# A change to a kernel

A Trainium2 kernel in raw Bass. Each change is traced through the code before it is run; then its result is given, and at the end why.

## The inputs

From the reference program:

~~~python
D_MODEL = 1024
BATCH = 1
SEQ = 256
DEPTH = 1
GRID_W = 64
CTX_LEN = 256
HG_HEADS = 4
HG_DK = 128
HG_DV = 128
GLA_HEADS = 4
GLA_DK = 64
GLA_DV = 128
GLA_GATE_RANK = 16
GLA_GATE_NORM = 16.0
HG_KW = HG_HEADS * HG_DK
HG_VW = HG_HEADS * HG_DV
GLA_KW = GLA_HEADS * GLA_DK
GLA_VW = GLA_HEADS * GLA_DV
D_MIX = HG_VW + GLA_VW
CHUNK = 64
PEER_HEADS = 8
PEER_NKEYS = 128
PEER_EXPERTS = PEER_NKEYS * PEER_NKEYS
PEER_DQ = 256
PEER_TOPK = 16
PEER_BLOCK = 128
ALPHA = (2.0 * DEPTH) ** 0.25
BETA = (8.0 * DEPTH) ** -0.25
EPS = 1e-6
LB_FLOOR = 1e-30
IN_SPLITS = (HG_KW, HG_KW, HG_KW, HG_VW, HG_VW, GLA_KW, GLA_KW, GLA_VW, GLA_VW, GLA_GATE_RANK, GLA_GATE_RANK)
D_IN = sum(IN_SPLITS)
IN_SPLIT_POINTS = [int(p) for p in np.cumsum(IN_SPLITS)[:-1]]
DEPTH_2 = 2
Q_BLOCK = 128
D_MIX_2 = D_MODEL
LRU_WIDTH = D_MIX_2 // 2
LRU_BLOCKS = 8
LRU_BLOCK_W = LRU_WIDTH // LRU_BLOCKS
CONV_W = 4
RG_C = 8.0
ATTN_WIDTH = D_MIX_2 - LRU_WIDTH
DIFF_HEADS = 4
DIFF_DH = DIFF_VDIM // 2
def setup_inputs(seed=0):
    out = dict(first_inputs(seed))
    for name, value in second_inputs(seed + 1).items():
        if name != "x":
            out[name + "_2"] = value
    return out
def setup_inputs(seed=0):
    import zlib
    import numpy as np
    out = dict(_drawn_inputs(seed))
    spreads = {}
    factors = {'ctx': 3.005,
     'c_ctx': 3.117,
     'b_ada': 3.127,
     'b_gk': 8.0,
     'hg_norm': 8.0,
     'gla_norm': 8.0,
     'ln1_g_2': 3.965,
     'ln2_g_2': 2.983,
     'gate_a_b_2': 8.0,
     'gate_x_b_2': 8.0,
     'lam_q1_2': 8.0,
     'lam_k1_2': 4.793,
     'lam_k2_2': 3.232,
     'subln_g_2': 8.0,
     'final_g_2': 2.889}
    for name, (base, spread) in spreads.items():
        noise = np.random.default_rng([zlib.crc32(name.encode()), seed]).standard_normal(out[name].shape)
        drawn = base * np.exp(spread * noise) if base else spread * noise
        out[name] = __import__('jax').numpy.asarray(drawn.astype(out[name].dtype))
    for name, factor in factors.items():
        out[name] = (out[name] * factor).astype(out[name].dtype)
    return out
~~~

## The kernel

This version passes the check below. Parts that the changes do not touch are left out, as marked.

~~~python
import math
from contextlib import ExitStack
import numpy as np
import concourse.bass as bass
from concourse import mybir
F32 = mybir.dt.float32
F32R = mybir.dt.float32r
I32 = mybir.dt.int32
U32 = mybir.dt.uint32
ALU = mybir.AluOpType
ACT = mybir.ActivationFunctionType
AX = mybir.AxisListType
P = 128
D = 1024
C = D // P
N = 256
# ... lines 17 to 53 left out
    at, out = 0, {}
# ... lines 55 to 62 left out
        self.sem = sem
        self.base = 0
    def at(self, k):
        return self.base + k
    def passed(self, k):
        self.base += k
class Steps:
    def __init__(self, eng, count, start=0):
        self.eng, self.count, self.k, self.start = eng, count, 0, start
# ... lines 72 to 77 left out
        self.nc, self.ctx = nc, ctx
# ... lines 79 to 87 left out
    def sb(self, ctx, name, shape, dt=F32):
        return ctx.enter_context(self.nc.sbuf_tensor(name, shape, dt))
    def count(self, name):
        if name not in self.counts:
            self.counts[name] = self.spare.pop() if self.spare else Count(self.ctx.enter_context(self.nc.semaphore(name)))
        return self.counts[name]
# ... lines 94 to 97 left out
        for count, k in reached:
# ... lines 99 to 139 left out
class Split:
    def __init__(self, core, ctx, name, source, n):
        self.source = source
        self.high, self.low = (core.sb(ctx, f"{name}_{part}", [P, C, n], F32R) for part in ("high", "low"))
        self.made = False
class Halver:
    def __init__(self, core, ctx, name):
        self.core = core
        self.tile_hi, self.tile_lo = (core.sb(ctx, f"{name}_tile_{part}", [P, 2, C, P], F32R) for part in ("high", "low"))
# ... lines 149 to 154 left out
        core, u = self.core, place % U
# ... lines 156 to 159 left out
    def lower(self, dve, place, i):
        core, slot = self.core, self.core.slot[place % U]
        if not isinstance(i, int) or place + 4 * i >= 2:
# ... lines 163 to 167 left out
        core, nc, skip = self.core, self.core.nc, not (opens and closes)
# ... lines 169 to 189 left out
    def passed(self, tiles, split_moving):
        self.hi_ready.passed(tiles)
        self.hi_used.passed(tiles + 2)
        self.lo_ready.passed(tiles + 2)
        self.moving_split.passed(C if split_moving else 0)
        self.low_split.passed(C if split_moving else 0)
# ... lines 196 to 315 left out
    shifted.passed(sum(C for g in groups if g[3] is not None))
def kernel_program(nc, a):
    with ExitStack() as ctx:
        core = Core(nc, ctx)
        vec = core.sb(ctx, "vec", [P, NVEC])
        const = core.sb(ctx, "const", [P, 4, P])
        core.avg = core.sb(ctx, "avg", [P, P])
        core.avg_head = core.sb(ctx, "avg_head", [P, P])
        core.zeros = core.sb(ctx, "zeros", [P, P])
        core.vcols = lambda name: vec[:, COLS[name][0]:COLS[name][0] + COLS[name][1]]
        core.col = lambda name, j: vec[:, COLS[name][0] + j:COLS[name][0] + j + 1]
        core.ident = const[:, 0, :]
        core.rot = const[:, 1, :]
        core.iota = const[:, 2, :]
        core.before = const[:, 3, :]
        core.x1 = core.sb(ctx, "x1", [P, C, N])
        core.mod = core.sb(ctx, "mod", [P, 48, 2])
        core.mod2 = core.sb(ctx, "mod2", [P, DEPTH_2 * 48, 1])
        core.c2s = core.sb(ctx, "c2s", [P, C, 1])
        core.gain = core.sb(ctx, "gain", [P, DEPTH_2, 2, C])
        core.rate = core.sb(ctx, "lru_rate", [P, DEPTH_2, 2, 4])
        first_mixer(core, a, vec, const)
        retrieval(core, a)
        core.h = core.sb(ctx, "h", [P, C, N])
# ... lines 340 to 348 left out
def front(core, ctx, a, vec, const):
# ... lines 350 to 356 left out
    def at(name, kb, shape, dt=F32):
        return nc.alloc_sbuf_tensor_at(name, shape, dt, offset=arena + int(kb * KB))
# ... lines 359 to 402 left out
    met = (((0, 0), (0, 1), (1, 0)), ((0, 1), (0, 0), (1, 1)))
# ... lines 404 to 448 left out
    with nc.Block() as block:
# ... lines 450 to 495 left out
        def _(act):
# ... lines 497 to 529 left out
            def empty(n):
# ... lines 531 to 534 left out
                elif w < 10:
# ... lines 536 to 539 left out
                elif w < 12:
                    j = 4 + w - 10
                    ins = nc.scalar.activation(as_grid(q[:, j:j + 1, :]), swap_grid(bank[:, NC:L].rearrange("p (o n) -> p o n", o=1)), ACT.Copy, scale=0.125)
                elif w < 16:
                    ins = nc.scalar.activation(q[:, w - 12, :], bank[:, 0:N], ACT.Copy)
                elif w < 24:
# ... lines 546 to 550 left out
            def factor(l):
                hh = 1 << l
                for k, (f, side, sign) in enumerate(((df, 1, 1.0), (df, 0, -1.0), (db, 0, 1.0), (db, 1, -1.0))):
# ... lines 554 to 556 left out
                    v = halves(flat(f), hh)[:, :, side, :]
# ... lines 558 to 674 left out
        def _(dve):
# ... lines 676 to 733 left out
            def sides(l):
# ... lines 735 to 737 left out
                for out, src, f, side in ((ql, flat(q), df, 1), (ql, flat(q), db, 0), (kl, kf, df, 0), (kl, kb, db, 1)):
                    nc.vector.tensor_tensor(halves(flat(out), hh)[:, :, side, :], halves(src, hh)[:, :, side, :],
                                            halves(flat(f), hh)[:, :, side, :], ALU.mult).then_inc(sided.sem, 1)
# ... lines 741 to 1110 left out
class CentredParts:
    def __init__(self, core, ctx_sb, name, x, out, gain, shift, banks):
        self.core, self.x, self.out, self.gain, self.shift = core, x, out, gain, shift
        self.mean, self.var = (b[:, 0:N] for b in banks)
        self.xc, self.sq = ctx_sb(f"{name}_centred", [P, C, N]), ctx_sb(f"{name}_squares", [P, C, N])
        self.std, self.rstd = (ctx_sb(f"{name}_{part}", [P, N]) for part in ("std", "rstd"))
        self.mean_ready, self.centred, self.squared, self.var_ready, self.std_ready, self.inverted, self.scaled, self.shifted = (
            core.count(f"{name}_{part}") for part in ("mean_ready", "centre_done", "square_done", "var_done", "std_done", "inverse_done", "scale_done", "shift_done"))
# ... lines 1119 to 1149 left out
    def passed(self):
        for count, k in ((self.mean_ready, 1), (self.centred, C), (self.squared, C), (self.var_ready, 1), (self.std_ready, 1), (self.inverted, 1),
                         (self.scaled, C), (self.shifted, C)):
            count.passed(k)
def mixer_output(core, a, mix, h, within):
# ... lines 1155 to 1201 left out
            act.wait_ge(loaded.sem, loaded.at(16))
            for t in range(C):
                nc.scalar.activation(xl[:, t, :], xl[:, t, :], ACT.Copy, scale=ALPHA).then_inc(doubled.sem, 1)
            one.scalar(act)
            two.scalar(act)
        @block.vector
        def _(dve):
            for t in range(C):
                dve.wait_ge(doubled.sem, doubled.at(t + 1))
                dve.wait_ge(used.sem, used.at(t + 1))
                nc.vector.scalar_tensor_tensor(pre[:, t, :], core.bank[t % 4][:, 0:N], core.mod[:, 16 + t, 0:1], xl[:, t, :], ALU.mult, ALU.add)\
                    .then_inc(added.sem, 1)
            dve.wait_ge(used.sem, used.at(C))
            one.vector(dve)
            dve.wait_ge(one.shifted.sem, one.shifted.at(C))
            two.vector(dve)
    for count, k in ((loaded, 16), (late_loaded, 16 * (C - U)), (doubled, C), (used, C), (added, C)):
        count.passed(k)
    for u in range(U):
        core.landed[u].passed(16)
    one.passed()
    two.passed()
    core.release("residual_loaded", "late_out_loaded", "residual_scaled", "residual_gated",
                 *(f"{name}_{part}" for name in ("norm_residual", "norm_modulated") for part in (
                     "mean_ready", "centre_done", "square_done", "var_done", "std_done", "inverse_done", "scale_done", "shift_done")))
EARLY_IN_CHOICE = 28
EARLY_IN_SPREAD = 12
EARLY = EARLY_IN_CHOICE + EARLY_IN_SPREAD
STAGES = 3
def retrieval(core, a):
    nc = core.nc
    early = nc.dram_tensor("early_activations", [P, EARLY * N], F32, kind="Internal").ap()
    with ExitStack() as ctx:
        sb = lambda name, shape, dt=F32: core.sb(ctx, name, shape, dt)
        with ExitStack() as cg:
            side = core.sb(cg, "picked_or_ada", [P, D])
            picked = side[:, 0:3 * N].rearrange("p (j n) -> p j n", j=3)
            split = Split(core, cg, "h", None, N)
            at = nc.sbuf_base
            weights = core.sb(cg, "weights", [P, N, P])
            def within(kb, name, shape, dt=F32):
                return nc.alloc_sbuf_tensor_at(name, shape, dt, offset=at + int(kb * 1024))
            with ExitStack() as c1:
                h = split.source = core.sb(c1, "h_whole", [P, C, N])
                stage = core.sb(c1, "early_stage", [P, STAGES, N])
                mixer_output(core, a, core.x1, h, within)
                qt = within(16, "qt", [P, 16, N])
                def to_q(dve, t, u):
                    return nc.vector.tensor_copy(qt[:, bass.ds(t, 1), :], core.bank[u][:, 0:N].rearrange("p (o n) -> p o n", o=1))
                with ExitStack() as c2:
# ... lines 1252 to 1261 stand in the diff
def choose(core, a, h, qt, picked, stage, early, within):
    nc = core.nc
    keys = within(32, "keys", [P, 2, P])
    places = iter([33, 73])
    at, names = 0, {}
    sets = []
    for tt in range(2):
        at = next(places)
        names = {}
        for name, shape, dt in (("s", [P, 16, P], F32), ("s_rest", [P, 16, P], F32), ("v", [P, HEADS, 2, TOPK], F32), ("vi", [P, HEADS, 2, TOPK], U32),
                                ("vif", [P, HEADS, 2, TOPK], F32), ("cand", [P, HEADS, 10, 8], F32), ("cand_rest", [P, HEADS, 10, 8], F32),
                                ("top", [P, HEADS, TOPK], F32), ("pos", [P, HEADS, TOPK], U32), ("rc", [P, 2, HEADS, TOPK], U32),
                                ("rcf", [P, 2, HEADS * TOPK], F32), ("last_row", [P, HEADS * TOPK], F32), ("abf", [P, 2, HEADS * TOPK], F32),
                                ("hit", [P, HEADS * TOPK, TOPK], F32), ("out", [P, 3, HEADS, TOPK], F32), ("tot", [P, HEADS], F32)):
            names[name] = within(at, f"{name}_{tt}", shape, dt)
            at += max(0.25, math.prod(shape[1:]) * 4 / 1024)
        sets.append(names)
    loaded, scored, own, expd, ready, turned, kept, scores_kept = (
        core.count(x) for x in ("keys_loaded", "keys_scored", "choose_vector_steps", "choice_exp", "choice_ready",
                                "choice_turned", "choice_kept", "scores_kept"))
    used, geled = core.tiles_used, core.count("early_gelu")
    stored = [core.count(f"early_stored_{k}") for k in range(STAGES)]
    TE = EARLY_IN_CHOICE
    EXP_AFTER = (8, 22)
    TURN_AFTER = 14
    with nc.Block() as block:
        @block.sync
        def _(sp):
            def store(n):
                sp.wait_ge(geled.sem, geled.at(n + 1))
                sp.dma_start(early[:, n * N:n * N + N], stage[:, n % STAGES, :]).then_inc(stored[n % STAGES].sem, 16)
            sp.dma_start(keys[:], a["keys"]).then_inc(loaded.sem, 16)
            sp.wait_ge(loaded.sem, loaded.at(16))
            for n in range(TE):
                sp.wait_ge(used.sem, used.at(n + 1))
                if n + 4 < TE + 3:
                    core.load_tile(sp, n % U, a["peer_u"][n + 4])
                else:
                    core.load_tile(sp, n % U, a["peer_v"][3])
                store(n)
        @block.tensor
        def _(pe):
            def scores(tt):
                for g in range(4):
                    for j in range(4):
                        t = 4 * g + j
                        last = nc.tensor.matmul(core.bank[4 * (1 - tt) + g][:, j * P:j * P + P], qt[:, t, tt * P:tt * P + P], keys[:, t % 2, :],
                                                start=True, stop=True)
                    last.then_inc(scored.sem, 1)
            def dot(n):
# ... lines 1312 to 1335 left out
        def _(dve):
# ... lines 1337 to 1365 left out
                nc.vector.tensor_tensor(out[:, 2], top[:], top[:, :, 0:1].broadcast_to([P, HEADS, TOPK]), ALU.subtract).then_inc(ready.sem, 1)
                steps.then(nc.vector.tensor_copy(rcf[:], rc[:].rearrange("p w h k -> p w (h k)")))
                row, place = rcf[:, 0, :], rcf[:, 1, :]
                nc.vector.scalar_tensor_tensor(last_row[:], row, 9.0, place, ALU.is_equal, ALU.mult)
                nc.vector.tensor_scalar(abf[:, 0, :], row, 1.0, 0.0, ALU.subtract, ALU.max)
                steps.then(nc.vector.tensor_scalar(abf[:, 1, :], row, 1.0, 8.0, ALU.is_equal, ALU.mult))
                nc.vector.tensor_tensor(abf[:, 0, :], abf[:, 0, :], last_row[:], ALU.add)
                steps.then(nc.vector.tensor_tensor(abf[:, 1, :], abf[:, 1, :], place, ALU.add))
                steps.then(nc.vector.tensor_tensor(abf[:, 1, :], abf[:, 1, :], last_row[:], ALU.subtract))
                for w in range(2):
                    steps.then(nc.vector.tensor_tensor(hit[:], abf[:, w, :].rearrange("p (m o) -> p m o", o=1).broadcast_to([P, HEADS * TOPK, TOPK]),
                                                       core.iota[:, 0:TOPK].rearrange("p (o n) -> p o n", o=1).broadcast_to([P, HEADS * TOPK, TOPK]),
                                                       ALU.is_equal))
                    h4 = hit[:].rearrange("p (h k) n -> p h k n", k=TOPK)
                    steps.then(nc.vector.tensor_tensor(h4, h4, vif[:, :, w:w + 1, :].broadcast_to([P, HEADS, TOPK, TOPK]), ALU.mult))
                    steps.then(nc.vector.tensor_reduce(out[:, w].rearrange("p h k -> p (h k)"), hit[:], AX.X, ALU.add))
                dve.wait_ge(expd.sem, expd.at(tt + 1))
                steps.then(nc.vector.tensor_reduce(tot[:], out[:, 2], AX.X, ALU.add))
                steps.then(nc.vector.reciprocal(tot[:], tot[:]))
                nc.vector.tensor_tensor(out[:, 2], out[:, 2], tot[:].rearrange("p (h o) -> p h o", o=1).broadcast_to([P, HEADS, TOPK]), ALU.mult)\
                    .then_inc(ready.sem, 1)
            for tt in range(2):
                pick(tt, **{name: t for name, t in sets[tt].items()})
            for tt in range(2):
                dve.wait_ge(turned.sem, turned.at(tt + 1))
                nc.vector.tensor_copy(picked[:, :, tt * P:tt * P + P], core.bank[tt][:, 0:3 * P].rearrange("p (j n) -> p j n", n=P))\
                    .then_inc(kept.sem, 1)
            n_own.append(steps.k)
        @block.scalar
        def _(act):
            for tt in range(2):
                for g in range(4):
                    act.wait_ge(scored.sem, scored.at(4 * tt + g + 1))
                    nc.scalar.activation(sets[tt]["s"][:, 4 * g:4 * g + 4, :], core.bank[4 * (1 - tt) + g][:, :].rearrange("p (j n) -> p j n", n=P), ACT.Copy)\
                        .then_inc(scores_kept.sem, 1)
            nc.scalar.activation(core.x1[:], core.x1[:], ACT.Copy, scale=ALPHA)
            for n in range(TE):
                act.wait_ge(used.sem, used.at(n + 1))
                if n >= STAGES:
                    act.wait_ge(stored[n % STAGES].sem, stored[n % STAGES].at(16 * (n // STAGES)))
                nc.scalar.activation(stage[:, n % STAGES, :], early_bank(core, n), ACT.Gelu_apprx_tanh).then_inc(geled.sem, 1)
                if n in EXP_AFTER:
                    tt = EXP_AFTER.index(n)
                    act.wait_ge(ready.sem, ready.at(2 * tt + 1))
                    out = sets[tt]["out"]
                    nc.scalar.activation(out[:, 2], out[:, 2], ACT.Exp).then_inc(expd.sem, 1)
    loaded.passed(16)
    for count, k in ((scored, 8), (own, n_own.pop()), (scores_kept, 8), (expd, 2), (ready, 4), (turned, 2), (kept, 2), (used, TE), (geled, TE)):
        count.passed(k)
    for u in range(U):
        core.landed[u].passed(16 * (TE // U))
# ... lines 1417 to 1423 stand in the diff
    G = 16
    R = EARLY_IN_SPREAD // STAGES
    one_a = core.sb(ctx, "one_a", [P, W, B, P])
    one_b = core.sb(ctx, "one_b", [P, W, B, P])
# ... lines 1428 to 1433 stand in the diff
    def first_keys(t0):
        return picked[:, 0:1, bass.ds(t0, B)].rearrange("p o b -> p b o").broadcast_to([P, B, P])
    with nc.Block() as block:
        @block.sync
        def _(sp):
            def store(i, r):
                sp.wait_ge(geled.sem, geled.at(r + 1) + i * STAGES)
                sp.dma_start(early[:, bass.ds(i * (STAGES * N) + (EARLY_IN_CHOICE + r) * N, N)], stage[:, r, :]).then_inc(stored[r].sem, 16)
            with sp.Fori(0, R - 1) as i:
                for r in range(STAGES):
# ... lines 1444 to 1449 stand in the diff
                store(R - 1, r)
        @block.vector
        def _(dve):
            dve.sem_inc(made.sem, W)
            with dve.Fori(0, R) as i:
                for k in range(G):
                    w, t0 = k % W, i * (G * B) + k * B
                    dve.wait_ge(made.sem, made.at(k + 1) + i * G)
                    nc.vector.tensor_tensor(one_a[:, w], iota_b, first_keys(t0), ALU.is_equal).then_inc(marked.sem, 1)
                    for j in range(B):
                        nc.vector.tensor_scalar(one_b[:, w, j, :], core.iota, picked[:, 1, bass.ds(t0 + j, 1)],
                                                picked[:, 2, bass.ds(t0 + j, 1)], ALU.is_equal, ALU.mult).then_inc(marked.sem, 1)
        @block.scalar
        def _(act):
            def gelu(i, r):
                act.wait_ge(used.sem, used.at(r + 1) + i * STAGES)
                act.wait_ge(stored[r].sem, stored[r].at(0) + i * 16)
                nc.scalar.activation(stage[:, r, :], core.bank[4 + r][:, 0:N], ACT.Gelu_apprx_tanh).then_inc(geled.sem, 1)
            with act.Fori(0, R) as i:
                for k in range(G):
                    act.wait_ge(made.sem, made.at(W + k + 1) + i * G)
                    nc.scalar.activation(weights[:, bass.ds(i * (G * B) + k * B, B), :], core.bank[k % W][:, :].rearrange("p (b n) -> p b n", n=P),
                                         ACT.Copy).then_inc(kept.sem, 1)
                    if k in (5, 11, 15):
                        gelu(i, (5, 11, 15).index(k))
        @block.tensor
        def _(pe):
            def dot_part(i, m):
                r, c = m // C, m % C
                if c == 0:
                    pe.wait_ge(core.landed[r].sem, core.landed[r].at(16) + i * 16)
                    pe.wait_ge(geled.sem, geled.at(r + 1 - STAGES) + i * STAGES)
                last = nc.tensor.matmul(core.bank[4 + r][:, 0:N], core.slot[r][:, c, :], h[:, c, :], start=(c == 0), stop=(c == C - 1))
                if c == C - 1:
                    last.then_inc(used.sem, 1)
            pe.sem_inc(kept.sem, W)
            with pe.Fori(0, R) as i:
                for k in range(G):
                    w = k % W
                    pe.wait_ge(marked.sem, marked.at((B + 1) * (k + 1)) + i * marks)
                    pe.wait_ge(kept.sem, kept.at(k + 1) + i * G)
                    for j in range(B):
                        last = nc.tensor.matmul(core.bank[w][:, j * P:j * P + P], one_b[:, w, j, :], one_a[:, w, j, :], start=True, stop=True)
                    last.then_inc(made.sem, 1)
                    for m in range(STAGES * C):
                        if m * G // (STAGES * C) == k:
                            dot_part(i, m)
    for c, k in ((marked, marks * R), (made, W + G * R), (kept, W + G * R), (used, EARLY_IN_SPREAD), (geled, EARLY_IN_SPREAD)):
        c.passed(k)
    for r in range(STAGES):
        core.landed[r].passed(16 * R)
        stored[r].passed(16 * R)
def idle_products(core, bank, n):
    for i in range(n):
        core.nc.tensor.matmul(core.bank[bank][:, :].rearrange("p (o n) -> p o n", o=4), core.zeros[:],
                              core.zeros[:].rearrange("p (o n) -> p o n", o=1).broadcast_to([P, 4, P]), start=True, stop=True)
def zero_banks(core, pe, banks):
    for b in banks:
        core.nc.tensor.matmul(core.bank[b][:, 0:1], core.zeros[:], core.zeros[:, 0:1], start=True, stop=False, skip_group_check=True)
def experts(core, ctx, a, weights, split, side, early):
    nc = core.nc
    E = EARLY
    act_g = core.sb(ctx, "act_g", [P, 2, N])
    act_lo = core.sb(ctx, "act_lo", [P, 2, N], F32R)
    act_hi = core.sb(ctx, "act_hi", [P, 2, N], F32R)
    slots = (side, core.sb(ctx, "ada_slot", [P, D]))
    acc = core.sb(ctx, "ada_sums", [P, D])
    used = core.tiles_used
# ... lines 1518 to 1523 stand in the diff
    SIDE = S * C
    PAIRS = (P - E) // 2
    GROUPS = E // 4
    THREES, TWOS = 16, 24
    TOTAL = E + 2 * (P - E)
    B0 = E // 4
    assert E % 8 == 0 and 3 * THREES + 2 * TWOS == SIDE and THREES + TWOS < PAIRS
    ada = a["ada_w_2"]
    def side_tiles(j):
        return [3 * j + k for k in range(3)] if j < THREES else [2 * j + THREES + k for k in range(2)] if j < THREES + TWOS else []
    with nc.Block() as block:
        @block.sync
        def _(sp):
            def load_ada(t):
                if t < SIDE:
                    if t >= 2:
                        sp.wait_ge(summed.sem, summed.at(t - 1))
                    if t > 1 and t % C == 1:
                        sp.wait_ge(column.sem, column.at(t // C))
                    sp.dma_start(slots[t % 2][:], ada[t]).then_inc(side_landed[t % 2].sem, 16)
            def load_group(g, k):
                sp.dma_start(slots[k][:], early[:, bass.ds(g * (4 * N), 4 * N)]).then_inc(side_landed[k].sem, 16)
            def refill(j, last=False):
                order = (a["peer_v"][E + 2 * j - 1], a["peer_u"][E + 2 * j + 1], a["peer_v"][E + 2 * j],
                         a["peer_v"][E + 2 * j + 1] if last else a["peer_u"][E + 2 * j + 2])
                now = side_tiles(j - 1)
                for u, tile in enumerate(order):
                    halver.reload(sp, u, B0 + j, tile)
                    if len(now) == 3 and u > 0:
# ... lines 1553 to 1562 stand in the diff
                    if r % 4 == 3:
                        sp.wait_ge(weigh_steps.sem, weigh_steps.at(r + 1) + g * 8)
                        load_group(g * 2 + (2 + r // 4), r // 4)
            for r in range(4):
                halver.reload(sp, E - 4 + r, 0, a["peer_v"][E - 4 + r])
            sp.wait_ge(weigh_steps.sem, weigh_steps.at(E - 4))
            load_ada(0)
            for r, tile in enumerate((a["peer_u"][E], a["peer_u"][E + 1], a["peer_v"][E], a["peer_u"][E + 2])):
                halver.reload(sp, E + r, 0, tile)
            sp.wait_ge(weigh_steps.sem, weigh_steps.at(E))
            load_ada(1)
            for j in range(1, PAIRS):
                refill(j, j == PAIRS - 1)
            for u in range(U):
                halver.reload(sp, TOTAL + u, 0, a["w_in_2"][u])
        @block.tensor
        def _(pe):
            def dot(place, i, w):
                halver.products(pe, place, i, lambda c: core.bank[w][:, 0:N], lambda c: split.high[:, c, :], lambda c: split.low[:, c, :], True, True)
            def add(place, i, w, stop=False):
                v_hi, v_lo = (t[:, place % 2].rearrange("p (b c) m -> p b (c m)", b=2) for t in (halver.tile_hi, halver.tile_lo))
                tokens = lambda t, tt: t[:, w, tt * P:tt * P + P]
                pe.wait_ge(halver.hi_ready.sem, halver.hi_ready.at(place + 1) + i * 4)
                for tt in range(2):
                    for part in (act_hi, act_lo):
                        for b in range(2):
                            last = nc.tensor.matmul(core.bank[4 + 2 * tt + b][:, :], tokens(part, tt), v_hi[:, b, :], start=False, stop=False,
                                                    skip_group_check=True)
                last.then_inc(halver.hi_used.sem, 1)
                pe.wait_ge(halver.lo_ready.sem, halver.lo_ready.at(place + 3) + i * 4)
                for tt in range(2):
                    for b in range(2):
                        last = nc.tensor.matmul(core.bank[4 + 2 * tt + b][:, :], tokens(act_hi, tt), v_lo[:, b, :], start=False, stop=stop,
                                                skip_group_check=True)
                last.then_inc(used.sem, 1)
            def add_rows(g):
                pe.wait_ge(summed.sem, summed.at(C) + g * C)
                for m in range(C):
                    last = nc.tensor.matmul(core.bank[2][:, bass.ds(g * C + m, 1)], slots[1][:, m * P:m * P + P], core.col("one", 0),
                                            start=True, stop=True)
                last.then_inc(column.sem, 1)
            def round_(j, rows=(None, None)):
                for w in range(2):
                    if rows[w] is not None:
                        add_rows(rows[w])
                    pe.wait_ge(geled.sem, geled.at(w + 1) + j * 2)
                    dot(1 + 2 * w, j + B0, 1 - w)
                    pe.wait_ge(weighed.sem, weighed.at(E + w + 1) + j * 2)
                    add(2 + 2 * w, j + B0, w)
            def rows_in(j):
# ... lines 1613 to 1660 left out
            act_to_high(0, 0)
            high(1, 0)
            for q in range(8):
                if q >= 1:
                    act.wait_ge(used.sem, used.at(q))
                act_to_high((q + 1) % 2, q + 1)
                high(q + 2, 0)
            with act.Fori(1, E // 8 - 1) as g:
                for r in range(8):
                    act.wait_ge(used.sem, used.at(r) + g * 8)
                    act_to_high((r + 1) % 2, r + 1, g * 8)
                    high(r + 2, g * 2)
            for q in range(E - 8, E):
                if q + 1 < E:
                    act.wait_ge(used.sem, used.at(q))
                    act_to_high((q + 1) % 2, q + 1)
                high(q + 2, 0)
            act.wait_ge(used.sem, used.at(E + 1))
            act.wait_ge(weighed.sem, weighed.at(E - 1))
            gelu(0)
            act_to_high(0, E)
            high(E + 2, 0)
            high(E + 3, 0)
            act.wait_ge(used.sem, used.at(E + 2))
            act.wait_ge(weighed.sem, weighed.at(E))
            gelu(1)
            act_to_high(1, E + 1)
            high(E + 4, 0)
            high(E + 5, 0)
            with act.Fori(1, PAIRS - 1) as j:
                round_(j)
            k = PAIRS - 1
            for w in range(2):
                act.wait_ge(used.sem, used.at(E + 2 * w + 4 * k))
                act.wait_ge(weighed.sem, weighed.at(E + w - 1 + 2 * k))
                gelu(w)
                act_to_high(w, E + w + 2 * k)
                if w == 0:
                    high(4 * (B0 + k) + 2, 0)
                    high(4 * (B0 + k) + 3, 0)
        @block.vector
        def _(dve):
            lower = lambda place, i: halver.lower(dve, place, i)
            def weigh(w, n, source, tile, i=0):
                dve.wait_ge(act_high.sem, act_high.at(n - 1) + i) if not isinstance(n, int) or n >= 2 else None
                dve.wait_ge(weighed.sem, weighed.at(n - 1) + i) if not isinstance(n, int) or n >= 2 else None
                row = weights[:, :, bass.ds(tile, 1)].rearrange("p t o -> p (t o)")
                nc.vector.tensor_tensor(act_g[:, w, :], source, row, ALU.mult).then_inc(weigh_steps.sem, 1)
            def act_to_low(w, n, i=0):
                dve.wait_ge(act_high.sem, act_high.at(n + 1) + i)
# ... lines 1711 to 1717 stand in the diff
                if isinstance(g, int) and q + 8 * g < 2:
                    pass
                else:
                    dve.wait_ge(used.sem, used.at(q - 1) + g * 8)
                act_to_low(q % 2, q, g * 8)
            def add_tile(t, g=0):
                c = t % C
                base = 16 * (GROUPS // 2)
                dve.wait_ge(side_landed[t % 2].sem, side_landed[t % 2].at(base + 16 * (t // 2 + 1)) + g * (16 * C // 2))
                if t > 0:
                    dve.wait_ge(summed.sem, summed.at(t) + g * C)
                row, by = slots[t % 2][:], core.c2s[:, c, :]
                if c == 0:
                    ins = nc.vector.tensor_scalar(acc[:], row, by, None, ALU.mult)
                else:
                    ins = nc.vector.scalar_tensor_tensor(row if c == C - 1 else acc[:], row, by, acc[:], ALU.mult, ALU.add)
                ins.then_inc(summed.sem, 1)
            def round_(j, tiles=((), ()), g=0):
                for w in range(2):
                    dve.wait_ge(geled.sem, geled.at(w + 2) + j * 2)
                    weigh(w, E + w, act_g[:, w, :], j * 2 + (E + w), j * 2)
                    if tiles[w]:
                        add_tile(tiles[w][0], g)
                    dve.wait_ge(used.sem, used.at(E + 2 * w - 1) + j * 4)
                    act_to_low(w, E + w, j * 2)
                    lower(2 + 2 * w, j + B0)
                    if len(tiles[w]) == 2:
                        add_tile(tiles[w][1], g)
                    lower(3 + 2 * w, j + B0)
            early_weigh(0)
            lower(0, 0)
            early_low(0)
            early_weigh(1)
            for r in range(8):
                lower(r + 1, 0)
                early_low(r + 1)
                early_weigh(r + 2)
            with dve.Fori(1, E // 8 - 1) as g:
                for r in range(8):
                    lower(r + 1, g * 2)
                    early_low(r + 1, g)
                    early_weigh(r + 2, g)
            for q in range(E - 8, E):
                lower(q + 1, 0)
                if q + 1 < E:
                    early_low(q + 1)
                if q + 2 < E:
                    early_weigh(q + 2)
            lower(E + 1, 0)
            for j in range(THREES):
                round_(j, ((3 * j, 3 * j + 1), (3 * j + 2,)))
            with dve.Fori(0, TWOS // 4) as g:
                for r in range(4):
                    t = 3 * THREES + 2 * r
                    round_(g * 4 + (THREES + r), ((t,), (t + 1,)), g)
            for j in range(THREES + TWOS, PAIRS - 1):
                round_(j)
            k = PAIRS - 1
            for w in range(2):
                dve.wait_ge(geled.sem, geled.at(w + 2 + 2 * k))
                weigh(w, E + w + 2 * k, act_g[:, w, :], E + w + 2 * k)
                dve.wait_ge(used.sem, used.at(E + 2 * w - 1 + 4 * k))
                act_to_low(w, E + w + 2 * k)
                if w == 0:
                    lower(4 * (B0 + k) + 2, 0)
                    lower(4 * (B0 + k) + 3, 0)
            dve.wait_ge(column.sem, column.at(S))
            for l in range(DEPTH_2):
                nc.vector.tensor_tensor(core.mod2[:, 48 * l:48 * l + 48, 0], core.bank[2][:, 48 * l:48 * l + 48], core.vcols(f"ada_b{l}"), ALU.add)\
                    .then_inc(added.sem, 1)
    used.passed(TOTAL)
    for u in range(U):
# ... lines 1790 to 1795 stand in the diff
def second_block(core, a):
    nc = core.nc
    with ExitStack() as ctx:
        sb = lambda name, shape, dt=F32: core.sb(ctx, name, shape, dt)
        cos = sb("cos", [P, N])
        sin = sb("sin", [P, N])
        hide = sb("hide", [P, 2, N])
        lam = sb("lam", [P, DEPTH_2, 1])
        x = core.x1
        router = sb("router_w", [P, C, EXPERTS])
        for l in range(DEPTH_2):
            m = lambda s, l=l: core.mod2[:, 48 * l + 8 * s:48 * l + 8 * s + 8, 0]
            moe = l % 2 == 1
            with ExitStack() as c1:
                mix_layer(core, c1, a, l, x, m, cos, sin, hide, lam, None if moe else lambda u: a["ffn_gu"][u % 2, u // 2], router if moe else None)
            with ExitStack() as c1:
                if moe:
                    routed_feed_forward(core, c1, a, x, m(5))
                else:
                    feed_forward(core, c1, a["ffn_gu"], a["ffn_d"], lambda u: a["w_in_2"][20 + u])
def lambda_init(l):
    return 0.8 - 0.6 * float(np.exp(-0.3 * l))
class NormParts:
    def __init__(self, core, ctx, name, x, out, gain, shift, bank):
        self.core, self.x, self.out, self.gain, self.shift, self.var = core, x, out, gain, shift, bank[:, 0:N]
        self.sq = core.sb(ctx, f"{name}_squares", [P, C, N])
        self.std, self.rstd = (core.sb(ctx, f"{name}_{part}", [P, N]) for part in ("std", "rstd"))
        self.squared, self.var_ready, self.std_ready, self.inverted, self.scaled, self.shifted = (core.count(f"{kind}_{part}") for kind in (name.rsplit("_", 1)[0],) for part in (
            "squared", "var_ready", "std_ready", "inverted", "scaled", "shifted"))
    def tensor(self, pe):
        for c in range(C):
            pe.wait_ge(self.squared.sem, self.squared.at(c + 1))
            last = self.core.nc.tensor.matmul(self.var, self.core.avg[:], self.sq[:, c, :], start=(c == 0), stop=(c == C - 1))
        last.then_inc(self.var_ready.sem, 1)
    def vector(self, dve):
        nc = self.core.nc
        dve.wait_ge(self.std_ready.sem, self.std_ready.at(1))
        nc.vector.reciprocal(self.rstd[:], self.std[:]).then_inc(self.inverted.sem, 1)
        dve.wait_ge(self.inverted.sem, self.inverted.at(1))
        for c in range(C):
            nc.vector.scalar_tensor_tensor(self.out[:, c, :], self.x[:, c, :], self.gain[:, c:c + 1], self.rstd[:], ALU.mult, ALU.mult)\
                .then_inc(self.scaled.sem, 1)
    def squares(self, act, ready=None):
        for c in range(C):
            if ready is not None:
                ready(c)
            self.core.nc.scalar.activation(self.sq[:, c, :], self.x[:, c, :], ACT.Square).then_inc(self.squared.sem, 1)
    def scalar(self, act):
        nc = self.core.nc
        act.wait_ge(self.var_ready.sem, self.var_ready.at(1))
        nc.scalar.activation(self.std[:], self.var, ACT.Sqrt, bias=self.core.col("eps", 0)).then_inc(self.std_ready.sem, 1)
# ... lines 1847 to 1849 left out
    def passed(self):
        for count, k in ((self.squared, C), (self.var_ready, 1), (self.std_ready, 1), (self.inverted, 1), (self.scaled, C), (self.shifted, C)):
            count.passed(k)
class FromFeedForward:
    def __init__(self, core, x, first, gate, products):
        self.core, self.x, self.first, self.gate, self.products = core, x, first, gate, products
# ... lines 1856 to 1865 left out
    def passed(self):
        self.added.passed(C)
class FromExperts:
    def __init__(self, core, x, first, room):
        self.core, self.x, self.first = core, x, first
# ... lines 1871 to 1877 left out
    def part(self, tt, half):
        return self.by_token[:, tt, 512 * half:512 * half + 512], self.core.bank[4 + 2 * tt + half][:, :]
    def tensor(self, pe):
        core, nc = self.core, self.core.nc
# ... lines 1882 to 1899 left out
    def vector(self, dve):
        core, nc, x = self.core, self.core.nc, self.x
        for half in range(2):
            out, bank = self.part(1, half)
# ... lines 1904 to 1928 left out
        core, nc = self.core, self.core.nc
# ... lines 1930 to 1936 left out
    def scalar(self, act):
        core, nc, x = self.core, self.core.nc, self.x
        for half in range(2):
            out, bank = self.part(0, half)
# ... lines 1941 to 1955 left out
    def passed(self):
        for count, k in ((self.kept_0, 2), (self.kept_1, 2), (self.turned, 4), (self.joined, C), (self.mean_ready, 1), (self.centred, C), (self.squared, C),
                         (self.var_ready, 1), (self.rooted, 1), (self.inverted, 1), (self.scaled, C), (self.moved, C), (self.gained, 4), (self.rated, 3),
                         (self.rate_steps, 3)):
            count.passed(k)
class Positions:
    def __init__(self, core, ctx, a, cos, sin, hide, lam):
        self.core, self.a, self.cos, self.sin, self.hide, self.lam = core, a, cos, sin, hide, lam
# ... lines 1964 to 1970 left out
        a, sem = self.a, self.loaded.sem
# ... lines 1972 to 1974 left out
    def vector(self, dve):
# ... lines 1976 to 1987 left out
        for part in (PI_A, PI_B, PI_C):
            steps.then(nc.vector.scalar_tensor_tensor(ang[:], turns[:], -part, ang[:], ALU.mult, ALU.add))
# ... lines 1990 to 2015 left out
    def passed(self):
        for count, k in ((self.loaded, 48), (self.own, self.steps.k), (self.angle, 2), (self.done, 4)):
            count.passed(k)
def mix_layer(core, ctx, a, l, x, mods, cos, sin, hide, lam, next_tiles, router):
# ... lines 2020 to 2057 left out
    with nc.Block() as block:
# ... lines 2059 to 2199 left out
        def _(act):
            def empty(n):
# ... lines 2202 to 2205 left out
                elif w < 8:
                    ins = nc.scalar.activation(gy[:, w - 4, :], bank[:, 0:N], ACT.Gelu_apprx_tanh)
                elif w < 16:
# ... lines 2209 to 2368 left out
    for count, k in ((gates_loaded, 16), (out_loaded, 16 * C), (emptied, T), (conved, 16), (gate_made, 8), (gated, 8), (lru_scaled, 4),
                     (lru_exp, 1), (lru_tanh, 1), (lru_sq, 1), (lru_ready, 1), (lru_root, 1), (lru_in, 2), (scanned, 4), (lru_mixed, 1), (half_turned, 4),
                     (half_used, 4), (roped, 4), (scored, 8), (softened, 16), (shifted, 8), (expd, 16), (finished, 16), (mixed, 8), (flipped, 4),
                     (flip_kept, 4), (o_made, 2), (o_squared, 8), (o_rooted, 1), (o_recip, 1), (o_normed, 2), (o_turned, 2), (heads_mixed, 2),
                     (out_made, 4), (out_added, 8), (used, T)):
# ... lines 2374 to 2378 left out
    for part in (opening, first, second, pos):
        if part is not None:
            part.passed()
def feed_forward(core, ctx, gu, down, next_tiles):
# ... lines 2383 to 2393 left out
    with nc.Block() as block:
# ... lines 2395 to 2405 left out
        def _(pe):
# ... lines 2407 to 2414 left out
            with pe.Fori(0, R2) as i:
                for u in range(U):
                    pe.wait_ge(ready.sem, ready.at(u + 1) + i * U)
                    part = lambda t: t[:, bass.ds(i * U + u, 1), :].rearrange("p o n -> p (o n)")
                    halver.products(pe, U * R1 + u, i, lambda m: core.bank[4 + m // 2][:, (m % 2) * N:(m % 2) * N + N],
                                    lambda m: part(hid_hi), lambda m: part(hid_lo), False, False)
# ... lines 2421 to 2473 left out
def routed_feed_forward(core, ctx, a, x, gate):
# ... lines 2475 to 2483 left out
    which, named, tab = sb("route_which", [P, MORE, EXPERTS]), sb("route_named", [P, MORE, EXPERTS]), sb("route_tab", [P, ROUNDS + 2])
# ... lines 2485 to 2489 left out
    last_added, end_squared, end_var, end_rooted, end_inverted, end_scaled, stored = (core.count(x) for x in (
# ... lines 2491 to 2529 left out
    with nc.Block() as block:
        @block.sync
        def _(sp):
# ... lines 2533 to 2544 left out
            for part in range(4):
                sp.wait_ge(end_scaled.sem, end_scaled.at(2 * part + 2))
                sp.dma_start(a["out"][:, 2 * part:2 * part + 2, :], core.h[:, 2 * part:2 * part + 2, :]).then_inc(stored.sem, 16)
            sp.wait_ge(stored.sem, stored.at(64))
        @block.tensor
        def _(pe):
            by_tile = lambda b: core.bank[b][:, :].rearrange("p (t m) -> p t m", t=4)
            def products(k, n, out, high, low, opens, closes):
                hi, lo = w_hi[n % NB], w_lo[n % NB]
                if n < T1:
                    part = lambda t, s: t[:, :, s * P:s * P + P]
                else:
                    part = lambda t, s: t[:, s, :].rearrange("p (t m) -> p t m", t=4)
                order = (0, 2, 1, 3) if n == T - 1 else (0, 1, 2, 3)
                pe.wait_ge(hi_ready.sem, hi_ready.at(n + 1) + k * T)
                for s in order:
                    nc.tensor.matmul(out(s), high(s), part(hi, s), start=s in opens, stop=False, skip_group_check=True)
                    nc.tensor.matmul(out(s), low(s), part(hi, s), start=False, stop=False, skip_group_check=True)
                pe.wait_ge(lo_ready.sem, lo_ready.at(n + 1) + k * T)
                for s in order:
                    last = nc.tensor.matmul(out(s), high(s), part(lo, s), start=False, stop=s in closes, skip_group_check=True)
# ... lines 2566 to 2590 left out
            def turn(k, j):
                pe.wait_ge(hid_made.sem, hid_made.at(j + 1) + k * J)
                if j < 2 and not isinstance(k, int):
                    pe.wait_ge(added.sem, added.at(8) + k * C)
                elif j >= 2:
# ... lines 2596 to 2599 left out
            def turn_pick(k):
                pe.wait_ge(columns.sem, columns.at(1) + k)
                if not isinstance(k, int):
# ... lines 2603 to 2630 left out
            def round_(k):
                first_round = isinstance(k, int)
# ... lines 2633 to 2669 left out
        def _(act):
# ... lines 2671 to 2695 left out
            def round_(k):
                for n in range(T):
# ... lines 2698 to 2701 left out
                    if n > 0 or not isinstance(k, int):
# ... lines 2703 to 2708 left out
                    if n == 1 and not isinstance(k, int):
# ... lines 2710 to 2727 left out
        def _(dve):
            def make_pick(k):
                e = k if isinstance(k, int) else expert_of(dve, k)
# ... lines 2731 to 2752 left out
            def take_shares(k):
                e = k if isinstance(k, int) else expert_of(dve, k)
# ... lines 2755 to 2808 left out
            def round_(k):
                for n in range(T):
                    if n > 0 or not isinstance(k, int):
                        low_tile(k, n)
                    if n == 1 and not isinstance(k, int):
                        for b in range(2):
                            low_outputs(k, b)
                    if 3 <= n < 7 and not isinstance(k, int):
# ... lines 2817 to 2895 left out
        at, n = COLS[name]
# ... lines 2897 to 2924 left out
    at = np.cumsum([0, 512, 512, 512, 512, 512, 256, 256, 512, 512, 16, 16])
# ... lines 2926 to 2965 left out
~~~

## The check

Each version is built for the chip and then run in the instruction-level simulator with its race detector on. The run must end, and the outputs must be finite and agree with the reference within bounds. A version can fail by a data race, a semaphore race, a deadlock, NaN or inf, wrong values, a read of memory that it has not written, or a refusal by the build. The simulator fills memory that was never written with NaN and refuses most reads of bytes that still belong to an earlier tile.

## Change 1, to the kernel above

~~~diff
--- before.py
+++ after.py
@@ -1252,10 +1252,10 @@
                     project_split(core, Halver(core, c2, "w_query"), lambda t: a["w_query"][t], 16, split, 0, N, to_q, lambda u: a["peer_u"][u])
                 choose(core, a, h, qt, picked, stage, early, within)
                 with ExitStack() as c2:
-                    spread_weights(core, c2, a, h, picked, weights, stage, early)
+                    spread_weights(core, c2, a, h, picked, weights, stage, early, side[:, 3 * N:4 * N])
             experts(core, cg, a, weights, split, side, early)
         core.release("keys_loaded", "keys_scored", "choose_vector_steps", "choice_exp", "choice_ready", "choice_turned", "choice_kept", "scores_kept",
-                     "early_gelu", *(f"early_stored_{k}" for k in range(STAGES)), "keys_marked", "weights_made", "weights_kept",
+                     "early_gelu", "early_tile_landed", *(f"early_stored_{k}" for k in range(STAGES)), "keys_marked", "weights_made", "weights_kept",
                      "expert_gelu", "expert_weighed", "weigh_steps", "act_high_made", "ada_landed_0", "ada_landed_1", "ada_rows_summed")
 def early_bank(core, n):
     return core.bank[4 + n % 4][:, 0:N]
@@ -1417,7 +1417,7 @@
     for k in range(STAGES):
         stored[k].passed(16 * len(range(k, TE, STAGES)))
 n_own = []
-def spread_weights(core, ctx, a, h, picked, weights, stage, early):
+def spread_weights(core, ctx, a, h, picked, weights, stage, early, early_tile):
     nc = core.nc
     B = 4
     W = 4
@@ -1428,6 +1428,7 @@
     marked, made, kept = core.count("keys_marked"), core.count("weights_made"), core.count("weights_kept")
     used, geled = core.tiles_used, core.count("early_gelu")
     stored = [core.count(f"early_stored_{k}") for k in range(STAGES)]
+    tile_landed = core.count("early_tile_landed")
     marks = (B + 1) * G
     iota_b = core.iota.rearrange("p (o n) -> p o n", o=1).broadcast_to([P, B, P])
     assert R * G * B == N
@@ -1444,6 +1445,8 @@
                     sp.wait_ge(used.sem, used.at(r + 1) + i * STAGES)
                     core.load_tile(sp, r, a["peer_u"][i * STAGES + (EARLY_IN_CHOICE + STAGES + r)])
                     store(i, r)
+            sp.wait_ge(stored[0].sem, stored[0].at(0))
+            sp.dma_start(early_tile, early[:, 0:N]).then_inc(tile_landed.sem, 16)
             for r in range(STAGES):
                 sp.wait_ge(used.sem, used.at(EARLY_IN_SPREAD - STAGES + r + 1))
                 core.load_tile(sp, r, a["peer_v"][r])
@@ -1518,6 +1521,7 @@
     geled, weighed, weigh_steps, act_high = (core.count(n) for n in ("expert_gelu", "expert_weighed", "weigh_steps", "act_high_made"))
     halver = Halver(core, ctx, "expert")
     side_landed = [core.count(f"ada_landed_{w}") for w in range(2)]
+    tile_landed = core.count("early_tile_landed")
     stored = [core.count(f"early_stored_{k}") for k in range(STAGES)]
     summed, column, added = core.count("ada_rows_summed"), core.fresh("ada_columns_made"), core.count("ada_added")
     S = DEPTH_2 * 6
@@ -1553,10 +1557,10 @@
                         load_ada(now[u - 1] + 2)
                     if len(now) == 2 and u % 2:
                         load_ada(now[u // 2] + 2)
+            sp.dma_start(slots[0][:, 0:3 * N], early[:, N:4 * N]).then_inc(side_landed[0].sem, 16)
+            load_group(1, 1)
             for k in range(STAGES):
                 sp.wait_ge(stored[k].sem, stored[k].at(0))
-            for k in range(2):
-                load_group(k, k)
             with sp.Fori(0, E // 8 - 1) as g:
                 for r in range(8):
                     halver.reload(sp, 4 + r, g * 2, a["peer_v"][g * 8 + (4 + r)])
@@ -1711,7 +1715,13 @@
                 nc.vector.tensor_tensor(act_lo[:, w, :], act_g[:, w, :], act_hi[:, w, :].bitcast(F32), ALU.subtract).then_inc(weighed.sem, 1)
             def early_weigh(q, g=0):
                 k, part = q // 4 % 2, q % 4
-                if part == 0:
+                if isinstance(g, int) and 8 * g + q < 4:
+                    if q == 0:
+                        dve.wait_ge(tile_landed.sem, tile_landed.at(16))
+                    if q == 1:
+                        dve.wait_ge(side_landed[0].sem, side_landed[0].at(16))
+                    part = (q + 3) % 4
+                elif part == 0:
                     dve.wait_ge(side_landed[k].sem, side_landed[k].at(16 * (q // 8 + 1)) + g * 16)
                 weigh(q % 2, q, slots[k][:, part * N:part * N + N], g * 8 + q, g * 8)
             def early_low(q, g=0):
@@ -1790,6 +1800,7 @@
         core.landed[u].passed(16 * (TOTAL // U))
     for w in range(2):
         side_landed[w].passed(16 * (GROUPS // 2 + SIDE // 2))
+    tile_landed.passed(16)
     for s, k in ((geled, P - E + 1), (weighed, P), (weigh_steps, P), (act_high, P), (summed, SIDE), (column, S), (added, DEPTH_2)):
         s.passed(k)
     halver.passed(TOTAL, False)
~~~

### Trace

1. The hunks, in order.
- `retrieval`: passes `side[:, 3 * N:4 * N]` as `early_tile`, and adds "early_tile_landed" to the release list.
- `spread_weights` signature and count: one new parameter, and `tile_landed`.
- `spread_weights` sync: after the loop, a wait on `stored[0].at(0)` and a DMA of `early[:, 0:N]` into `early_tile`, +16 on `tile_landed`.
- `experts` counts: `tile_landed` under the same name.
- `experts` sync: a DMA of `early[:, N:4 * N]` into `slots[0][:, 0:3 * N]`, then `load_group(1, 1)` into `slots[1]`. Both now stand before the three `stored[k]` waits; they stood after them.
- `early_weigh`: new waits and `part` for tiles 0 to 3.
- Tail: `tile_landed.passed(16)`.

2. Is `side[:, 3N:4N]` free during the spread? `side` is [P, 1024] and `picked = side[:, 0:3 * N]`, so picked owns columns 0..767 and the new DMA writes 768..1023. The vector engine reads only `picked[:, 0..2]`. The bytes are disjoint, and `side` lives in `cg`, so it survives into `experts`. This closes.

3. Has tile 0 landed in DRAM before the new read? `choose` stores tiles 0..27, tile n on `stored[n % 3]`, and passes 160, 144 and 144. The wait `stored[0].at(0)` in the spread therefore means that all ten r=0 stores of `choose` have landed, tile 0 among them. Stores in flight then touch tiles 28 and later, other columns of `early`. The level was already reached: `gelu(0, 0)` waited for it before `geled` rose, and `store(0, 0)` waited on `geled`. Later increments cannot make this wait ambiguous. This closes.

4. Have tiles 1..7 landed when `experts` reads them without a wait on `stored`? In `choose`, act at n=10 waits `stored[1].at(48)`, which covers tiles 1, 4 and 7; n=8 covers tiles 2 and 5; n=9 covers tiles 0, 3 and 6. The sync engine then waits `geled.at(n + 1)` in `store(n)`. The DRAM reads are ordered through act, on the same issuing engine. The source side closes.

5. Destination of the three-tile load: `slots[0][:, 0:3N]` is `picked`. The last `store(R - 1, 2)` waits `geled` at 12. That gelu follows act's wait for k=15 of i=3 on `made`, which follows the tensor engine's wait for `marked` at 80 + 240 = 320, the last of the vector engine's marks. All reads of `picked` precede the load. This closes.

6. Destination of `load_group(1, 1)`: `slots[1]` is `core.sb(ctx, "ada_slot", [P, D])`, allocated in `experts` with `ctx` = `cg`. Which bytes are those? In `retrieval`, `cg` holds `side`, the split halves and `weights`; then `c1` allocates `h_whole` and `early_stage`, and `c2` holds `one_a` and `one_b`. `experts(...)` is called at the indentation of `with ExitStack() as c1`, so c1 is closed and its space is given out again.

7. Offsets per partition after the end of `weights`, in bytes.
- `h_whole` [P, 8, 256] fp32: 0..8191.
- `early_stage` [P, 3, 256] fp32: 8192..11263, so stage 0 is 8192..9215, stage 1 is 9216..10239, and stage 2 is 10240..11263.
- In `experts`: `act_g` 0..2047, `act_lo` 2048..4095, `act_hi` 4096..6143, `ada_slot` 6144..10239, `ada_sums` 10240..14335.

So `ada_slot` covers the last 2 KiB of `h_whole` and the whole of stages 0 and 1. `within` places at fixed offsets inside the region and, as used, does not alter this stack order.

8. Who still reads stages 0 and 1 at that time? The last trip outside the sync loop does, for r = 0..2, `store(R - 1, r)`: `sp.dma_start(early[...], stage[:, r, :]).then_inc(stored[r].sem, 16)`. With R = 4 these are tiles 37, 38 and 39. They read `stage[:, 0]` and `stage[:, 1]` by DMA. Is their completion waited for inside the spread? Act's `gelu(i, r)` waits `stored[r].at(0) + i * 16`; at i = 3 that is base + 48, the stores of i = 0..2. Nothing there waits for base + 64. After `stored[r].passed(16 * R)` the value base + 64 becomes `at(0)`, and the only printed wait for it is `sp.wait_ge(stored[k].sem, stored[k].at(0))` in `experts`.

9. Before the change those waits preceded both group loads. Now `load_group(1, 1)` is issued first. Could the queue keep order? Both DMAs are issued by sync, but the Trainium skill's DMA page says two DMAs through one engine are not ordered and that only the full completion increment orders them. Descriptors on the 16 engines run independently, and the store's reads of stage 1 need not be done when the load writes the same bytes.

Could the end of the `nc.Block` order them? The code gives a Block no wait on a DMA semaphore, and the explicit waits at the head of `experts` exist for these stores. A barrier of the engines would not itself show that a DMA issued by sync has finished. So the write of `early[:, 4N:8N]` into `ada_slot` and the reads of `stage[:, 0]` and `stage[:, 1]` by the last stores are unordered. This is a write after read on SBUF; if the write came first, tiles 37 and 38 in DRAM would hold the wrong data.

10. The same question for `slots[0]`: it is `side`, which does not overlap the stage. `h_whole` under `ada_slot` is read by the tensor engine, whose last dots precede `used`, act's gelu and the `geled` at 12 that sync waited on. Both of these close; the stage is the one that does not.

11. `early_weigh`: q=0 gives part 3 after `tile_landed` 16; q=1 gives part 0 after `side_landed[0]` 16; q=2 and q=3 give parts 1 and 2. These match columns N..4N loaded at 0..3N. q=4 waits `side_landed[1]` at 16, and q=8 waits `side_landed[0]` at 32. Inside the loop g is a register, so the old branch holds. For q=34..39 the sum is above 3. Reload of `slots[0]` waits `weigh_steps.at(4)`, after both partial loads were waited for. Values and counts close.

12. Does the vector engine's first weigh lose an ordering? Its wait on `tile_landed` comes from a DMA issued before the last stores, so it no longer carries act's final copies into `weights`. Whether the Block's end orders the engines is not shown in the printed lines, so this is left open and the verdict does not need it.

13. `tile_landed` is passed once by 16, and both functions use one name and base. This closes.

14. Ranking: the certain fault is step 9, on every schedule, since no wait separates the final stage stores from the load into `ada_slot`. The race detector should meet it when `experts` issues `load_group(1, 1)`. The possible ordering gap of step 12 is second and is the same class. The forecast is a data race on the reused bytes of `early_stage`.

Verdict before the run: it fails with a data race (chance of passing: 8 in 100).

### Result

The version passed the check. It also gave the right result on a Trainium2 chip.

## Why change 1 passed

A near version failed with a semaphore race:

~~~text
SemaphoreRace: DVE (I-9037) waits for semaphore $178 level_gaps_forward >= 87, which can be met by SP (I-4031) (incremented it to 87) and also by SP (I-5508) (incremented it to 103): on hardware the wait may pass after either.
~~~

From that version to this one:

~~~diff
--- before.py
+++ after.py
@@ -1256,5 +1256,5 @@
             experts(core, cg, a, weights, split, side, early)
         core.release("keys_loaded", "keys_scored", "choose_vector_steps", "choice_exp", "choice_ready", "choice_turned", "choice_kept", "scores_kept",
-                     "early_gelu", *(f"early_stored_{k}" for k in range(STAGES)), "keys_marked", "weights_made", "weights_kept",
+                     "early_gelu", "early_tile_landed", *(f"early_stored_{k}" for k in range(STAGES)), "keys_marked", "weights_made", "weights_kept",
                      "expert_gelu", "expert_weighed", "weigh_steps", "act_high_made", "ada_landed_0", "ada_landed_1", "ada_rows_summed")
 def early_bank(core, n):
@@ -1429,5 +1429,5 @@
     used, geled = core.tiles_used, core.count("early_gelu")
     stored = [core.count(f"early_stored_{k}") for k in range(STAGES)]
-    tile_landed = core.count("ada_landed_0")
+    tile_landed = core.count("early_tile_landed")
     marks = (B + 1) * G
     iota_b = core.iota.rearrange("p (o n) -> p o n", o=1).broadcast_to([P, B, P])
@@ -1503,5 +1503,4 @@
         core.landed[r].passed(16 * R)
         stored[r].passed(16 * R)
-    tile_landed.passed(16)
 def idle_products(core, bank, n):
     for i in range(n):
@@ -1523,4 +1522,5 @@
     halver = Halver(core, ctx, "expert")
     side_landed = [core.count(f"ada_landed_{w}") for w in range(2)]
+    tile_landed = core.count("early_tile_landed")
     stored = [core.count(f"early_stored_{k}") for k in range(STAGES)]
     summed, column, added = core.count("ada_rows_summed"), core.fresh("ada_columns_made"), core.count("ada_added")
@@ -1717,6 +1717,8 @@
                 k, part = q // 4 % 2, q % 4
                 if isinstance(g, int) and 8 * g + q < 4:
-                    if q < 2:
-                        dve.wait_ge(side_landed[0].sem, side_landed[0].at(16 * q))
+                    if q == 0:
+                        dve.wait_ge(tile_landed.sem, tile_landed.at(16))
+                    if q == 1:
+                        dve.wait_ge(side_landed[0].sem, side_landed[0].at(16))
                     part = (q + 3) % 4
                 elif part == 0:
@@ -1799,4 +1801,5 @@
     for w in range(2):
         side_landed[w].passed(16 * (GROUPS // 2 + SIDE // 2))
+    tile_landed.passed(16)
     for s, k in ((geled, P - E + 1), (weighed, P), (weigh_steps, P), (act_high, P), (summed, SIDE), (column, S), (added, DEPTH_2)):
         s.passed(k)
~~~

The riskiest place is the first weigh of tiles 0 to 3, now fed by two separate DMAs. `tile_landed.at(16)` counts only the early-tile DMA, and `side_landed[0].at(16)` counts the three-tile load. The near version put both on `ada_landed_0`. After `tile_landed.passed(16)`, the q = 0 wait `side_landed[0].at(16 * q)` stood at 87. SP I-4031 reached that with the early tile, and I-5508, going to 103, could help fill it. Between the two SP waits on `used` and `geled`, but no printed wait is for the early tile to land. The DMA page gives the rule: two DMAs in flight need separate semaphores when a wait is meant for only one of them. This version gives the early tile its own.

The load into `ada_slot` does overwrite bytes 8192 to 10239, the old stages 0 and 1. The last stores only read them. The DMA page says that when a later descriptor on one queue of one SDMA engine completes, an earlier one has finished reading. Both DMAs are issued by SP over 128 partitions, so each partition likely falls to the same engine. This likely protects the write after read; the run names no protector.

`weights` crosses a Block boundary. Act writes it in `spread_weights`, and the vector engine's first weigh in `experts` reads it with no printed wait that covers act's last copies. The version passed, so the Block's end likely orders finished engine work.

The trace in hindsight. Step 9 went wrong. It cited the page for "two DMAs through one engine are not ordered" and dropped the rest: within one queue of one SDMA engine, the earlier DMA is guaranteed to have finished reading, though not writing. `store(R - 1, r)` reads `stage` and `load_group(1, 1)` writes it, so the hazard is write after read, the case the guarantee covers. Both are SP DMAs of 128 partitions; comparing their directions and engine shares would have pointed to it. Step 14's "on every schedule" therefore had no ground, and an absent wait alone could not make it certain. Step 10's remark that the stage does not close, and the verdict, rest on the same error.

Step 12 raised a real question: `weigh(0)` no longer carries act's last copies through `stored`. It left it open. The passing version has that access, so the Block's end is likely the ordering. Steps 3, 11 and 13 count the landings correctly, but step 13 does not say why a separate semaphore is needed.

To carry over. When a wait is removed between two DMAs of one issuing queue, check whether the earlier one reads or writes the shared bytes and whether the engine split matches: the DMA page promises finished reads, not finished writes. Give each DMA in flight that is waited for on its own a semaphore of its own, unless every increment that its wait does not count is ordered after that wait or after the increments that the wait counts.
